# A change to a kernel

A Trainium2 kernel in raw Bass. Each change is traced through the code before it is run; then its result is given, and at the end why.

## The inputs

From the reference program:

~~~python
D_MODEL = 1024
BATCH = 1
SEQ = 512
DEPTH = 2
DEC_BATCH = 8
DEC_SEQ = 8
PAST_LEN = 4096
PAGE_SIZE = 128
N_A_LAYERS = DEPTH // 2
N_B_LAYERS = DEPTH - N_A_LAYERS
D_RNN = D_MODEL
RG_BLOCKS = 8
RG_BLOCK_W = D_RNN // RG_BLOCKS
CONV_W = 4
RG_C = 8.0
HEAD_DIM = 64
N_HEADS = D_MODEL // HEAD_DIM
N_KV_HEADS = 4
GROUP = N_HEADS // N_KV_HEADS
WINDOW = 128
ROPE_THETA = 10000.0
N_KEYS = 128
N_EXPERTS = N_KEYS * N_KEYS
PEER_HEADS = 8
PEER_TOPK = 16
D_KEY = 256
PEER_CHUNK = 128
EPS = 1e-6
kernel_name = 'yoco_rglru_swa_sink_peer_step'
_drawn_inputs = setup_inputs
def setup_inputs(seed: int = 0) -> dict:
    key = jax.random.key(seed)
    ks = jax.random.split(key, 32)
    f32 = jnp.float32
    def nrm(k, shape, scale):
        return jax.random.normal(k, shape, f32) * scale
    def gain(k, shape):
        return 1.0 + 0.02 * jax.random.normal(k, shape, f32)
    na, nb = N_A_LAYERS, N_B_LAYERS
    a0 = jax.random.uniform(ks[10], (na, D_RNN), f32, 0.9, 0.999)
    return {
        'x_prompt': nrm(ks[0], (BATCH, SEQ, D_MODEL), 1.0),
        'x_sample': nrm(ks[1], (DEC_BATCH, DEC_SEQ, D_MODEL), 1.0),
        'state_conv': nrm(ks[2], (na, DEC_BATCH, CONV_W - 1, D_RNN), 1.0),
        'state_h': nrm(ks[3], (na, DEC_BATCH, D_RNN), 0.5),
        'cache_k': nrm(ks[4], (DEC_BATCH, WINDOW, N_KV_HEADS, HEAD_DIM), 1.0),
        'cache_v': nrm(ks[5], (DEC_BATCH, WINDOW, N_KV_HEADS, HEAD_DIM), 1.0),
        'rg_norm': gain(ks[6], (na, D_MODEL)),
        'rg_w_in': nrm(ks[7], (na, D_MODEL, 2 * D_RNN), D_MODEL ** -0.5),
        'rg_conv_w': nrm(ks[8], (na, CONV_W, D_RNN), CONV_W ** -0.5),
        'rg_conv_b': nrm(ks[9], (na, D_RNN), 0.02),
        'rg_wa': nrm(ks[11], (na, RG_BLOCKS, RG_BLOCK_W, RG_BLOCK_W), RG_BLOCK_W ** -0.5),
        'rg_ba': nrm(ks[12], (na, D_RNN), 0.02),
        'rg_wx': nrm(ks[13], (na, RG_BLOCKS, RG_BLOCK_W, RG_BLOCK_W), RG_BLOCK_W ** -0.5),
        'rg_bx': nrm(ks[14], (na, D_RNN), 0.02),
        'rg_lambda': jnp.log(a0) - jnp.log1p(-a0),
        'rg_w_out': nrm(ks[15], (na, D_RNN, D_MODEL), D_RNN ** -0.5),
        'kv_norm': gain(ks[16], (D_MODEL,)),
        'w_kv': nrm(ks[17], (D_MODEL, 2 * N_KV_HEADS * HEAD_DIM), D_MODEL ** -0.5),
        'attn_norm': gain(ks[18], (nb, D_MODEL)),
        'w_q': nrm(ks[19], (nb, D_MODEL, N_HEADS * HEAD_DIM), D_MODEL ** -0.5),
        'sinks': nrm(ks[20], (nb, N_HEADS), 1.0),
        'w_o': nrm(ks[21], (nb, N_HEADS * HEAD_DIM, D_MODEL), (N_HEADS * HEAD_DIM) ** -0.5),
        'ffn_norm': gain(ks[22], (DEPTH, D_MODEL)),
        'peer_wq': nrm(ks[23], (DEPTH, D_MODEL, PEER_HEADS * D_KEY), D_MODEL ** -0.5),
        'peer_subkeys': nrm(ks[24], (DEPTH, 2, N_KEYS, D_KEY // 2), (D_KEY // 2) ** -0.5),
        'peer_u': nrm(ks[25], (DEPTH, N_EXPERTS, D_MODEL), D_MODEL ** -0.5),
        'peer_v': nrm(ks[26], (DEPTH, N_EXPERTS, D_MODEL), 0.1),
        'final_norm': gain(ks[27], (D_MODEL,)),
    }
def setup_inputs(seed=0):
    import zlib
    import numpy as np
    out = dict(_drawn_inputs(seed))
    spreads = {}
    factors = {'rg_ba': 8.0,
     'rg_bx': 7.859,
     'kv_norm': 2.856,
     'attn_norm': 8.0,
     'sinks': 12.006,
     'ffn_norm': 5.47,
     'final_norm': 9.624}
    for name, (base, spread) in spreads.items():
        noise = np.random.default_rng([zlib.crc32(name.encode()), seed]).standard_normal(out[name].shape)
        drawn = base * np.exp(spread * noise) if base else spread * noise
        out[name] = __import__('jax').numpy.asarray(drawn.astype(out[name].dtype))
    for name, factor in factors.items():
        out[name] = (out[name] * factor).astype(out[name].dtype)
    return out
~~~

## The kernel

This version passes the check below. Parts that the changes do not touch are left out, as marked.

~~~python
from contextlib import ExitStack
import concourse.bass as bass
from concourse import mybir
F32 = mybir.dt.float32
F32R = mybir.dt.float32r
U32 = mybir.dt.uint32
ALU = mybir.AluOpType
ACT = mybir.ActivationFunctionType
X = mybir.AxisListType.X
P = 128
D = 1024
NC = D // P
TP, NB, TS = 512, 8, 8
T = TP + NB * TS
H2 = T // 2
# ... lines 16 to 19 left out
WIN = 128
NQB = TP // WIN
PH, TOPK = 8, 16
KEYS = 128
DN = 384
# ... lines 25 to 27 left out
NA = KEYS * DN // TP
SMP = NB * TS
S0 = SMP
# ... lines 31 to 36 left out
PAIRS = sum(n * w for _, n, w in PAIR_ROWS)
C_ID, C_IOTA, C_FOLD = 0, P, 2 * P
C_COS = C_FOLD + SMP
# ... lines 40 to 43 left out
(N_RG, N_F0, N_KV, N_AT, N_F1, N_FIN) = (NC * i for i in range(6))
# ... lines 45 to 51 left out
P_SKS = P_SINK + NH
P_SK = P_SKS + 1
P_N = P_SK + 4 * KEYS
# ... lines 55 to 75 left out
(X_IN, X_OUT, X_F0, X_KV, X_AT, X_O, X_F1) = range(7)
# ... lines 77 to 101 left out
def groups_of(m):
    lo = min(int(max(0, m - GROUP0) * GROUPS_PER_TILE), DN // 4)
    hi = min(int(max(0, m + 1 - GROUP0) * GROUPS_PER_TILE), DN // 4)
    return range(lo, hi)
# ... lines 106 to 126 left out
        self.eng, self.sem, self.n = eng, sem, 0
    def did(self, ins):
        ins.then_inc(self.sem, 1)
        self.n += 1
    def settle(self):
        self.eng.wait_ge(self.sem, self.n)
class Span:
    def __init__(self, nc, at, end):
        self.nc, self.at, self.end = nc, at, end
    def take(self, name, shape, dt=F32):
        size = 4
        for n in shape[1:]:
            size *= n
        t = self.nc.alloc_sbuf_tensor_at(name, shape, dt, offset=self.at, align_bytes=32)
        self.at += -(-size // 32) * 32
        assert self.at <= self.end, (name, self.at, self.end)
        return t
SB_LO, SB_HI = 16512, 229344
def decoder(nc, xin, consts, params, wts, wv, stconv, kcT, kc, vc, uT, u, v,
            yT, convP, hOut, kNew, vNewP, vNewS, kKeep, vKeep, convS, gate_dram, s_dram):
    with ExitStack() as ctx:
        sems = {}
        def sem(name):
            if name not in sems:
                sems[name] = ctx.enter_context(nc.semaphore(name))
            return sems[name]
        ps = ctx.enter_context(nc.psum_tensor("ps", [P, 8, 512], F32))
        base = Span(nc, SB_LO, SB_HI)
# ... lines 155 to 161 stand in the diff
        keepP = base.take("keepP", [P, NC, CW - 1])
        keepS = base.take("keepS", [P, NC, NB, CW - 1])
        hlast = base.take("hlast", [P, NC, 1 + NB])
        raw_at = base.at
        raw = base.take("raw", [P, 4, NC, P])
        low = Span(nc, raw_at, SB_HI).take("low", [P, 4, NC, P], F32R)
        high = base.take("high", [P, 3, NC, P], F32R)
        x_at = base.at
        xh = base.take("xh", [P, NC, T], F32R)
        xl = base.take("xl", [P, NC, T], F32R)
        xn_at = base.at
        xn = base.take("xn", [P, NC, T])
        free_at = base.at
        ident = cst[:, C_ID:C_ID + P]
        iota = cst[:, C_IOTA:C_IOTA + P]
        fold = cst[:, C_FOLD:C_FOLD + SMP]
        st = Span(nc, free_at, SB_HI)
        gate = st.take("gate", [P, NC, T])
        xpre_at = st.at
        xpre = st.take("xpre", [P, NC, TP + CW - 1])
        xpreS = st.take("xpreS", [P, NC, NB, TS + CW - 1])
        dec = Span(nc, xpre_at, st.at).take("dec", [P, NC, T])
        out_at = st.at
        xc = st.take("xc", [P, NC, T])
        outR = Span(nc, out_at, st.at).take("outR", [P, OUTS, NC, P])
        outL = Span(nc, out_at, st.at).take("outL", [P, OUTS, NC, P], F32R)
# ... lines 188 to 192 left out
        st = Span(nc, x_at, xn_at)
# ... lines 194 to 196 left out
        st = Span(nc, free_at, SB_HI)
# ... lines 198 to 202 left out
        rot_at = st.at
        rot = st.take("rot", [P, 2, T])
        rc = st.take("rc", [P, 2, T])
        wv_at = st.at
        wv_sb = st.take("wv_sb", [P, NC, NKV * HD])
        st = Span(nc, rot_at, wv_at)
        pss = st.take("pss", [P, NB, WIN + TS])
        pssT = st.take("pssT", [P, NB, P])
# ... lines 211 to 217 stand in the diff
        rowsB = st.take("rowsB", [P, ROWS // 2, D])
        phid = st.take("phid", [P, S0 + S1])
# ... lines 220 to 225 left out
        top_at = st.at
# ... lines 227 to 236 left out
        gblk_at = st.at
        gblk = st.take("gblk", [P, 2, KEYS, GB])
        st = Span(nc, top_at, gblk_at)
        hotA = st.take("hotA", [P, HOTS, KEYS])
        hotB = st.take("hotB", [P, HOTS, KEYS])
        gt = Span(nc, top_at, gblk_at).take("gt", [P, 2, NGB, GE * GB])
        st = Span(nc, gblk_at, SB_HI)
# ... lines 244 to 248 left out
        st = Span(nc, gblk_at, SB_HI)
        raw2 = st.take("raw2", [P, 4, NC, P])
        low2 = Span(nc, gblk_at, SB_HI).take("low2", [P, 4, NC, P], F32R)
        hh = st.take("hh", [P, 3, DN], F32R)
        hl = st.take("hl", [P, 3, DN], F32R)
        rowsA = Span(nc, xn_at, free_at).take("rowsA", [P, ROWS // 2, D])
        st = Span(nc, x_at, xn_at)
# ... lines 256 to 265 left out
        def halves(lo):
            return ps[:, lo:lo + 2, 0:H2]
        def two(ap):
            return ap.rearrange("p (h t) -> p h t", h=2)
# ... lines 270 to 274 left out
            return ps[:, b:b + 2, :].rearrange("p b n -> p (b n)")
        v_tiles = v.rearrange("(l a b) d -> l a b d", l=2, b=KEYS)
        s_pairs = s_dram.rearrange("l a p n -> l (a p n)").rearrange("l (g p n) -> l g p n", p=P, n=2 * DN)
# ... lines 278 to 287 stand in the diff
            for h in range(2):
                spq.dma_start(xT[:, 4 * h:4 * h + 4], xin[:, 4 * h:4 * h + 4]).then_inc(sem(f"x_loaded{h}"), 16)
            spq.dma_start(prm[:, :], params).then_inc(sem("params_loaded"), 16)
            def load_weights(lo, hi):
                for w in range(lo, hi):
# ... lines 293 to 369 left out
            spq.dma_start(kNew, kR[:, :, TP - WIN:T]).then_inc(sem("out_done"), 16)
# ... lines 371 to 378 left out
            for c in range(0, NC, 2):
                spq.wait_ge(sem("y_ready"), c + 2)
                spq.dma_start(yT[:, c:c + 2], xn[:, c:c + 2]).then_inc(sem("out_done"), 16)
            spq.wait_ge(sem("states_out"), 48)
            spq.wait_ge(sem("out_done"), 16 * (3 + NC // 2))
        @block.gpsimd
# ... lines 385 to 390 stand in the diff
            def out_split(f):
                pool.wait_ge(sem("out_loaded"), 16 * OUTS)
                pool.tensor_copy(outH[:, f], outR[:, f]).then_inc(sem("out_high"), 1)
# ... lines 394 to 396 left out
            def gate_output(f):
# ... lines 398 to 402 left out
                pool.tensor_tensor(xn[:, f], rg[:, f], gate[:, f], ALU.mult).then_inc(sem("x_whole"), 1)
            def split_weights(lo, hi):
                for w in range(lo, hi):
                    if w == W_A:
                        pool.wait_ge(sem("pre_copied"), NC)
                        pool.wait_ge(sem("d_free"), NC)
                        pool.tensor_copy(keepP[:, :, :], xpre[:, :, TP:TP + CW - 1])
# ... lines 410 to 467 left out
            for l, (lo, hi) in enumerate(((0, W_K), (W_K, W_N))):
                split_weights(lo, hi)
# ... lines 470 to 472 left out
        def _(act):
            def square(s):
                if s > 1:
                    act.activation(eps[:, 1:2], eps[:, 0:1], ACT.Sqrt)
                if s in (2, 4):
# ... lines 478 to 480 left out
                    act.activation(xn[:, :, TP:T], xT[:, :, TP:T], ACT.Square).then_inc(sem("sq_ready"), 1)
                    for c in range(NC):
# ... lines 483 to 490 stand in the diff
                        act.wait_ge(sem("d_free"), (D_OUT, D_O)[s // 3] + c + 1)
                    elif c % 4 == 0:
                        act.wait_ge(sem(f"x_loaded{c // 4}"), 16)
                    act.activation(xn[:, c], xT[:, c], ACT.Square).then_inc(sem("sq_ready"), 1)
                    if s and c >= NC - 2:
                        high_weight(s // 3, c - NC + 2)
                if not s:
                    act.wait_ge(sem("ones_ready"), 1)
# ... lines 499 to 505 stand in the diff
                act.wait_ge(sem("tile_done"), tiles_made(w - 2))
                act.activation(high[:, w % 2], raw[:, w % 2], ACT.Copy).then_inc(sem("qh_ready"), 1)
            def split_x(k):
                for c in range(NC):
                    act.wait_ge(sem("x_whole"), k * NC + c + 1)
                    act.activation(xh[:, c], xn[:, c], ACT.Copy).then_inc(sem("xh_ready"), 1)
            def rg_lru():
                square(0)
                act.activation(sp[:, 0], prm[:, P_LAM:P_LAM + NC], ACT.Exp, scale=-1.0
# ... lines 515 to 518 left out
                act.wait_ge(sem("pad_ready"), 1)
                act.wait_ge(sem("st_loaded"), 16)
                for f in range(NC):
# ... lines 522 to 524 left out
                    act.activation(xpre[:, f, CW - 1:CW - 1 + H2], ps[:, b, 0:H2], ACT.Copy)
                    act.activation(xpre[:, f, CW - 1 + H2:CW - 1 + TP], ps[:, b + 1, 0:TP - H2], ACT.Copy
                                   ).then_inc(sem("pre_copied"), 1)
                    act.activation(xpreS[:, f, :, CW - 1:],
                                   ps[:, b + 1, TP - H2:H2].rearrange("p (b s) -> p b s", b=NB),
                                   ACT.Copy).then_inc(sem("d_free"), 1)
                def take_gate(f):
                    act.wait_ge(sem("tile_done"), D_GATE[f] + 1)
                    act.activation(two(gate[:, f]), halves(dbank(D_GATE[f])), ACT.Copy).then_inc(sem("d_free"), 1)
# ... lines 534 to 536 left out
                def gelu_late_gate(f):
                    act.wait_ge(sem("tile_done"), D_GATE[f] + 1)
                    act.activation(two(gate[:, f]), halves(dbank(D_GATE[f])), ACT.Gelu_apprx_tanh
                                   ).then_inc(sem("d_free"), 1)
                for k, (d0, dst, bias) in enumerate(((D_A, rg, P_BA), (D_X, ig, P_BX))):
                    take_gate(k)
                    for f in range(NC):
                        act.wait_ge(sem("tile_done"), d0 + f + 1)
                        act.activation(two(dst[:, f]), halves(dbank(d0 + f)), ACT.Sigmoid,
                                       bias=prm[:, bias + f:bias + f + 1]).then_inc(sem("d_free"), 1)
# ... lines 547 to 559 left out
                for f in range(NC):
                    act.wait_ge(sem("m2_ready"), f + 1)
                    act.activation(rg[:, f], rg[:, f], ACT.Sqrt, scale=-1.0).then_inc(sem("mult_ready"), 1)
# ... lines 563 to 568 left out
            def queries(l):
                d0 = (D_PQ0, D_PQ1)[l]
                def copy_scores(j):
# ... lines 572 to 575 left out
                    act.activation(sc[:, j % SCR].rearrange("p t k -> p (t k)"), ps[:, 4 + j % 2, 0:n], ACT.Copy)
                    act.activation(scL[:, j], ps[:, 4 + j % 2, n:], ACT.Copy).then_inc(sem("sc_copied"), 1)
                for f in range(2 * PH):
# ... lines 579 to 586 left out
                    act.activation(two(qT[:, f % 6]), halves(dbank(d0 + f)), ACT.Copy).then_inc(sem("d_free"), 1)
# ... lines 588 to 591 left out
            def high_tile(l, m):
# ... lines 593 to 600 left out
                act.activation(high[:, (m + 2) % 3], tile_raw(m), ACT.Copy).then_inc(sem("hi_ready"), 1)
            def hidden(l):
# ... lines 603 to 606 left out
                def copy_slots(t):
                    act.wait_ge(sem("turned"), after("turned", l, t + 1))
                    act.activation(slotT[:, :, t * P:(t + 1) * P],
                                   ps[:, TURN, 0:3 * P].rearrange("p (a t) -> p a t", a=3),
                                   ACT.Copy).then_inc(sem("slot_ready"), 1)
                def weigh_ones(g):
                    act.wait_ge(sem("ones_made"), after("ones_made", l, g + 1))
                    for i in range(4):
                        n, k = 4 * g + i, (4 * g + i) % HOTS
                        ins = act.activation(hotB[:, k], hotB[:, k], ACT.Copy, scale=slotT[:, 2, n:n + 1])
                    ins.then_inc(sem("hot"), 1)
                def copy_gates(g):
# ... lines 619 to 622 left out
                    act.activation(gblk[:, b % 2, :, g * 4 % GB:g * 4 % GB + 4],
                                   ps[:, 2 + g % 2, :].rearrange("p (t k) -> p k t", t=4),
                                   ACT.Copy).then_inc(sem("g_copied"), 1)
# ... lines 626 to 660 left out
            def output(l):
                def high_hidden(n):
# ... lines 663 to 665 left out
                    act.activation(hh[:, n % 3], sring[:, n // 2 % 4, n % 2], ACT.Copy
# ... lines 667 to 678 left out
                for c in (0, 2):
                    act.activation(ytok[:, c], wide(YC[c]), ACT.Copy).then_inc(sem("y_copied"), 1)
            def rope_shift(first_tile, n):
                for f in range(n):
# ... lines 683 to 686 left out
                    for q in range(4):
                        src = 32 * (q ^ 1)
                        ins = act.activation(two(rot[32 * q:32 * q + 32, d % 2]),
                                             ps[src:src + 32, dbank(d):dbank(d) + 2, 0:H2], ACT.Copy)
# ... lines 691 to 696 stand in the diff
                act.activation(vtok[0:NB * TS, 4], ps[0:NB * TS, 6, 0:NKV * HD], ACT.Copy
                               ).then_inc(sem("v_ready"), 1)
                act.wait_ge(sem("tile_done"), D_Q)
                split_x(X_AT)
                rope_shift(D_Q, NC)
                def exps(u):
                    p, m = pr[:, u % PRS], sm[:, u % PRS]
                    act.wait_ge(sem("pmax"), item_of(u) + 1)
                    for g in range(GRP):
                        act.activation(p[:, g], p[:, g], ACT.Exp, bias=m[:, 1, g:g + 1],
# ... lines 707 to 710 left out
                for u in range(UNITS):
# ... lines 712 to 714 left out
                    act.activation(prT[:, u % 2].rearrange("p (b j) k -> p b (j k)", b=2), ps[:, 2:4, :],
                                   ACT.Copy).then_inc(sem("prT_ready"), 1)
# ... lines 717 to 722 left out
                    if u == TURN_AT:
                        act.wait_ge(sem("sturn"), 1)
                        act.activation(pssT[:, :, :].rearrange("p (b j) k -> p b (j k)", b=2), ps[:, 2:4, :],
                                       ACT.Copy).then_inc(sem("pssT_ready"), 1)
                    if u == TURN_AT + 1:
                        act.wait_ge(sem("sturn"), 2)
                        act.activation(pssN[:, :, :].rearrange("p (b j) k -> p b (j k)", b=2), ps[0:TS, 2:4, :],
                                       ACT.Copy).then_inc(sem("pssT_ready"), 1)
# ... lines 731 to 743 left out
        def _(dve):
            chain = Chain(dve, sem("dve_chain"))
            def add_squares(s, c):
                dve.wait_ge(sem("sq_ready"), SQ[s] + c + 1)
                if c > 1:
                    dve.wait_ge(sem("sq_added"), SUMMED * SUM_AT[s] + c - 1)
# ... lines 750 to 766 stand in the diff
            def add_residual(d0, s):
                for f in range(NC):
                    dve.wait_ge(sem("tile_done"), d0 + f + 1)
                    dve.tensor_tensor(two(xT[:, f]), two(xT[:, f]), halves(dbank(d0 + f)), ALU.add
# ... lines 771 to 773 left out
            def rg_lru():
                dve.wait_ge(sem("params_loaded"), 16)
                norm_stats(0)
                norm_apply(N_RG, X_IN)
# ... lines 778 to 787 left out
                chain.did(dve.reciprocal(sp[:, 1], sp[:, 1]))
                chain.settle()
                chain.did(dve.tensor_tensor(sp[:, 2], sp[:, 2], sp[:, 0], ALU.mult))
                chain.settle()
                dve.scalar_tensor_tensor(sp[:, 3], sp[:, 2], -8.0, sp[:, 1], ALU.mult, ALU.mult
                                         ).then_inc(sem("softplus_step"), 1)
                for f in range(NC):
                    dve.wait_ge(sem("pre_copied"), f + 1)
                    dve.wait_ge(sem("d_free"), D_IN + f + 1)
                    outs = (xc[:, f, 0:TP], xc[:, f, TP:T].rearrange("p (b s) -> p b s", b=NB))
                    def tap(k):
                        return (xpre[:, f, k:k + TP], xpreS[:, f, :, k:k + TS])
                    for k in range(CW):
                        w = prm[:, P_CW + k * NC + f:P_CW + k * NC + f + 1]
                        for o, i in zip(outs, tap(k)):
                            if k == 0:
                                ins = dve.tensor_scalar(o, i, w, prm[:, P_CB + f:P_CB + f + 1],
                                                        ALU.mult, ALU.add)
                            else:
                                ins = dve.scalar_tensor_tensor(o, i, w, o, ALU.mult, ALU.add)
# ... lines 808 to 812 left out
                for f in range(NC):
                    dve.wait_ge(sem("d_free"), D_X + f + 1)
                    chain.did(dve.tensor_tensor(ig[:, f], ig[:, f], xc[:, f], ALU.mult))
                chain.settle()
                dve.memset(mark[:, :], 0.0).then_inc(sem("xc_used"), 1)
                for f in range(NC):
                    dve.wait_ge(sem("dec_ready"), f + 1)
                    chain.did(dve.tensor_tensor(xn[:, f], dec[:, f], dec[:, f], ALU.mult))
                chain.settle()
                starts = dec[:, :, TP:T].rearrange("p c (b s) -> p c b s", b=NB)[:, :, :, 0]
                bstarts = ig[:, :, TP:T].rearrange("p c (b s) -> p c b s", b=NB)[:, :, :, 0]
                chain.did(dve.tensor_tensor(ah0[:, :, :], starts,
                                            prm[:, P_H0:P_H0 + NC * NB].rearrange("p (c b) -> p c b", c=NC),
                                            ALU.mult))
                chain.settle()
                chain.did(dve.memset(starts, 0.0))
                for f in range(NC):
                    dve.wait_ge(sem("tanh_ready"), f + 1)
                    dve.scalar_tensor_tensor(rg[:, f], xn[:, f], 1.0, rg[:, f], ALU.add, ALU.mult
                                             ).then_inc(sem("m2_ready"), 1)
                lag = 5
                for f in range(NC + lag):
                    if f < NC:
                        dve.wait_ge(sem("mult_ready"), f + 1)
                        chain.did(dve.tensor_tensor(ig[:, f], ig[:, f], rg[:, f], ALU.mult))
                    if f >= lag:
                        low_half(X_OUT, f - lag)
                    if f < NC:
# ... lines 841 to 843 left out
                        dve.tensor_tensor_scan(rg[:, f], dec[:, f], ig[:, f], 0.0, ALU.mult, ALU.add
                                               ).then_inc(sem("scanned"), 1)
                dve.wait_ge(sem("scanned"), NC)
                chain.did(dve.tensor_copy(hlast[:, :, 0:1], rg[:, :, TP - 1:TP]))
                dve.tensor_copy(hlast[:, :, 1:1 + NB],
                                rg[:, :, TP:T].rearrange("p c (b s) -> p c b s", b=NB)[:, :, :, TS - 1]
# ... lines 850 to 884 left out
            def stage1_samples(l, q):
                def scores(a):
                    return ps[:, SCS, a * KEYS:(a + 1) * KEYS]
                best, at = svS[:, 2 * q:2 * q + 2], siS[:, 2 * q:2 * q + 2]
# ... lines 889 to 892 left out
                for a in range(2):
                    chain.did(dve.max_index(at[:, a, 0:8], best[:, a, 0:8], scores(a)))
# ... lines 895 to 900 left out
                for a in range(2):
                    chain.did(dve.max_index(at[:, a, 8:16], best[:, a, 8:16], scS2[:, a]))
                chain.settle()
            def experts(l):
                rows_done = 0
                def dots(n):
                    nonlocal rows_done
                    for k in range(rows_done, min(rows_done + n, GATH)):
                        c = k % (S0 + S1)
                        row = row_slot(k)
                        if k == S0 + S1:
                            dve.wait_ge(sem("phid_ready"), after("phid_ready", l, 1))
                            chain.did(dve.tensor_tensor(phid[:, 0:S0], phid[:, 0:S0], pgate[:, 0:S0], ALU.mult))
                            chain.settle()
                        if k == S0 + S1 + S0:
                            dve.wait_ge(sem("phid_ready"), after("phid_ready", l, 2))
                            chain.did(dve.tensor_tensor(phid[:, S0:], phid[:, S0:], pgate[:, S0:], ALU.mult))
# ... lines 918 to 921 left out
                        if k < S0 + S1:
                            if k == 0:
                                dve.wait_ge(sem("xs_done"), after("xs_done", l, 1))
                            dve.scalar_tensor_tensor(row, row, 1.0, wide(XS0 if k < S0 else XS1), ALU.mult, ALU.mult,
# ... lines 926 to 936 left out
                def best_pairs(svt, sit, nh, g, ex, ia, ib, free=None, between=None):
# ... lines 938 to 943 left out
                    at = 0
# ... lines 945 to 1012 left out
                    for a in range(2):
                        chain.did(dve.tensor_tensor(
                            eq[a], eq[a], f4[:, :, a].unsqueeze(2).broadcast_to([P, nh, TOPK, TOPK]),
                            ALU.mult))
# ... lines 1017 to 1022 left out
                def take_rows(lo, ns, ia, ib):
                    chain.did(dve.tensor_scalar(ia, ia, float(KEYS), float(l * KEYS * KEYS), ALU.mult, ALU.add))
                    chain.settle()
                    dve.tensor_tensor(pick[:, lo:lo + ns], ia, ib, ALU.add).then_inc(sem("picked"), 1)
                def normalise(n, nh, ex):
# ... lines 1028 to 1030 left out
                    chain.did(dve.reciprocal(exs[:, 1, 0:nh], exs[:, 0, 0:nh]))
                    chain.settle()
                    return dve.tensor_tensor(ex, ex, exs[:, 1, 0:nh].unsqueeze(2).broadcast_to([P, nh, TOPK]),
                                             ALU.mult)
# ... lines 1035 to 1059 left out
                def gate_hidden(n):
# ... lines 1061 to 1066 left out
                    dve.tensor_tensor(hb, hb, gt[:, n // GE % 2, :, n % GE * GB:(n % GE + 1) * GB], ALU.mult
# ... lines 1068 to 1128 left out
                dve.tensor_tensor(xT[:, :, TP:T], xT[:, :, TP:T], ps[:, ACC, :].rearrange("p (c t) -> p c t", c=NC),
                                  ALU.add).then_inc(sem("y_added"), 1)
                for k in range(NC):
                    dve.wait_ge(sem("y_turned"), after("y_turned", l, k + 1))
                    dve.tensor_tensor(xT[:, k, 0:TP], xT[:, k, 0:TP], ps[:, (2, 3, 0, 1)[k % 4], :], ALU.add
# ... lines 1134 to 1136 left out
            def rope(d0, n, dst):
                for f in range(n):
# ... lines 1139 to 1141 left out
                    chain.did(dve.tensor_tensor(rot[:, r], rot[:, r], atc[:, C_SIN - C_COS:C_SIN - C_COS + T], ALU.mult))
                    dve.tensor_tensor(two(rc[:, r]), halves(dbank(d)), two(atc[:, 0:T]), ALU.mult
# ... lines 1144 to 1149 left out
            def attention():
                dve.wait_ge(sem("atc_loaded"), 16)
                norm_stats(2)
                norm_apply(N_KV, X_KV)
                rope(D_K, 2, kR)
                dve.wait_ge(sem("roped"), 2)
# ... lines 1156 to 1162 stand in the diff
                                ).then_inc(sem("qS_ready"), 1)
                ob = xn
                dve.wait_ge(sem("tile_done"), D_O)
                def scale_max(k, u):
                    n, kv = divmod(u, NKV)
                    p, m = pr[:, u % PRS], sm[:, u % PRS]
                    lo = 0 if n else WIN
                    w = 2 * WIN - lo
# ... lines 1171 to 1173 left out
                    chain.did(dve.scalar_tensor_tensor(
                        p[:, :, lo:], sbank(k).rearrange("p b (g k) -> p (b g) k", g=2)[:, :, lo:],
                        HD ** -0.5, atc[:, C_MP - C_COS + lo:C_MP - C_COS + 2 * WIN].unsqueeze(1).broadcast_to([P, GRP, w]),
                        ALU.mult, ALU.add))
# ... lines 1178 to 1182 left out
                    sk = prm[:, P_SINK + kv * GRP:P_SINK + (kv + 1) * GRP]
                    chain.did(dve.tensor_tensor(m[:, 0, 0:GRP], m[:, 0, 0:GRP], sk, ALU.max))
                    chain.settle()
                    chain.did(dve.tensor_scalar(m[:, 1, 0:GRP], m[:, 0, 0:GRP], -1.0, None, ALU.mult))
# ... lines 1187 to 1189 left out
                def normalise(u):
# ... lines 1191 to 1194 left out
                    chain.did(dve.reciprocal(m[:, 5, 0:GRP], m[:, 4, 0:GRP]))
                    chain.settle()
                    dve.tensor_tensor(p, p, m[:, 5, 0:GRP].unsqueeze(2).broadcast_to([P, GRP, 2 * WIN]),
                                      ALU.mult).then_inc(sem("p_ready"), 1)
# ... lines 1199 to 1208 left out
                def sample_scale(k, h):
                    dve.wait_ge(sem("p_scores"), k + 1)
                    chain.did(dve.scalar_tensor_tensor(
# ... lines 1212 to 1214 left out
                        ALU.mult, ALU.add))
                    chain.settle()
                    dve.memset(mark[:, :], 0.0).then_inc(sem("pmax"), 1)
                def sample_max():
                    chain.did(dve.tensor_reduce(smS[:, 0], pss[:, :, :], X, ALU.max))
                    chain.settle()
                    chain.did(dve.tensor_scalar(smS[:, 0], smS[:, 0], prm[:, P_SKS:P_SKS + 1], None, ALU.max))
                    chain.settle()
                    chain.did(dve.tensor_scalar(smS[:, 3], smS[:, 0], -1.0, prm[:, P_SKS:P_SKS + 1], ALU.mult, ALU.add))
# ... lines 1224 to 1227 left out
                def sample_normalise():
# ... lines 1229 to 1233 left out
                    chain.did(dve.reciprocal(smS[:, 5], smS[:, 4]))
                    chain.settle()
                    dve.tensor_tensor(pss[:, :, :], pss[:, :, :],
                                      smS[:, 5].unsqueeze(2).broadcast_to([P, NB, WIN + TS]), ALU.mult
                                      ).then_inc(sem("s_ready"), 1)
                def sample_keep(bb):
                    dve.wait_ge(sem("s_out"), bb + 1)
                    for g in range(GRP):
                        e = g % 2
                        ins = dve.tensor_copy(
                            ob[e * HD:(e + 1) * HD, :, TP:T].rearrange("p (k c) (b s) -> p c b k s", k=NKV, b=NB)
# ... lines 1245 to 1280 left out
            for l, (s, off) in enumerate(((1, N_F0), (3, N_F1))):
# ... lines 1282 to 1284 left out
                norm_apply(off, (X_F0, X_F1)[l])
                experts(l)
            norm_stats(4)
# ... lines 1288 to 1293 stand in the diff
                    chunks = range(NC)
                else:
                    pe.wait_ge(sem("sq_added"), SUMMED * (SUM_AT[s] + 1))
                    chunks = (0, NC - 2, NC - 1)
# ... lines 1298 to 1307 stand in the diff
                    pe.wait_ge(sem("d_free"), d - 1)
                a, b = high[:, w % 2], low[:, 2 + w % 2]
                for c in range(NC):
                    if xk is not None:
                        pe.wait_ge(sem("xl_ready"), xk * NC + c + 1)
                    for j, (m, x) in enumerate(((a, xh), (a, xl), (b, xh))):
                        for h in range(2):
                            ins = pe.matmul(ps[:, dbank(d) + h, 0:H2], m[:, c], x[:, c, h * H2:(h + 1) * H2],
# ... lines 1316 to 1320 left out
            def rg_gates(w, d0):
                pe.wait_ge(sem(f"w_loaded{w % 2}"), 16 * loads_made(w))
                for f in range(NC):
# ... lines 1324 to 1326 left out
                    for h in range(2):
                        ins = pe.matmul(ps[:, dbank(d) + h, 0:H2], raw[:, w % 2, f],
                                        xc[:, f, h * H2:(h + 1) * H2], start=True, stop=True)
                    ins.then_inc(sem("tile_done"), 1)
# ... lines 1331 to 1341 stand in the diff
                    for f in range(OUTS):
                        for j, (w, x) in enumerate(((outH, xh), (outH, xl), (outL, xh))):
                            for h in range(2):
                                ins = pe.matmul(ps[:, dbank(D_OUT + f) + h, 0:H2], w[:, f, c],
                                                x[:, c, h * H2:(h + 1) * H2],
# ... lines 1347 to 1351 left out
            def experts(l):
                w0, d0 = (W_PQ0, W_PQ1)[l], (D_PQ0, D_PQ1)[l]
                def scores(j):
# ... lines 1355 to 1357 left out
                    sk = prm[:, P_SK + (2 * l + j % 2) * KEYS:P_SK + (2 * l + j % 2 + 1) * KEYS]
# ... lines 1359 to 1362 left out
                def sample_scores(q):
                    if q:
                        pe.wait_ge(sem("scS_read"), after("scS_read", l, q))
                    for j in range(4 * q, 4 * q + 4):
                        e, a = j // 2 % 2, j % 2
                        sk = prm[:, P_SK + (2 * l + a) * KEYS:P_SK + (2 * l + a + 1) * KEYS]
                        ins = pe.matmul(ps[e * SMP:(e + 1) * SMP, SCS, a * KEYS:(a + 1) * KEYS],
                                        qT[:, j % 6, TP:T], sk, start=True, stop=True)
# ... lines 1371 to 1381 left out
                def sparse_x():
                    for e in range(2):
                        for c in range(NC):
                            pe.matmul(ps[e * SMP:(e + 1) * SMP, XS0 + c // 4, (c % 4) * P:(c % 4 + 1) * P],
                                      xn[:, c, TP:T], ident, start=True, stop=True)
                    pe.wait_ge(sem("sc_copied"), after("sc_copied", l, 2 * PH))
                    for c in range(NC):
                        ins = pe.matmul(ps[:, XS1 + c // 4, (c % 4) * P:(c % 4 + 1) * P],
                                        xn[:, c, DN:TP], ident, start=True, stop=True)
# ... lines 1391 to 1409 left out
                def down(n):
# ... lines 1411 to 1425 left out
                                ins = pe.matmul(ps[:, YC[c] + d, :], h[:, n % 3, c * P:(c + 1) * P],
                                                w[:, d * 512:(d + 1) * 512], start=(n == 0 and i == 0),
                                                stop=(n == KEYS - 1 and i == 2))
# ... lines 1429 to 1435 stand in the diff
                    for c in range(NC):
                        ins = pe.matmul(ps[:, ACC, c * SMP:(c + 1) * SMP], accS0[:, c * P:(c + 1) * P], fold,
                                        start=True, stop=True)
                    ins.then_inc(sem("fold_done"), 1)
                    for k in range(NC):
# ... lines 1441 to 1444 left out
                            ins = pe.transpose(ps[:, (2, 3, 0, 1)[k % 4], c * P:(c + 1) * P], src, ident)
                        ins.then_inc(sem("y_turned"), 1)
# ... lines 1447 to 1459 stand in the diff
                for f in range(2 * PH):
                    project_tile(w0 + f, d0 + f, None if f else (X_F0, X_F1)[l])
# ... lines 1462 to 1477 left out
                    down(n)
                residual()
# ... lines 1480 to 1491 stand in the diff
                def scores(k, u):
                    n, kv = divmod(u, NKV)
                    ks = max(0, n - 1) * WIN
                    lo = 0 if n else WIN
                    for g in range(GRP):
                        ins = pe.matmul(sbank(k)[:, g // 2, (g % 2) * 256 + lo:(g % 2 + 1) * 256],
# ... lines 1498 to 1500 left out
                def sample_scores(k, h):
# ... lines 1502 to 1504 left out
                    for b in range(4 * h, 4 * h + 4):
                        for kv in range(NKV):
# ... lines 1507 to 1509 left out
                            ins = pe.matmul(o[:, WIN:], q, kR[:, kv, TP + b * TS:TP + (b + 1) * TS],
# ... lines 1511 to 1587 left out
def _shape_constants():
# ... lines 1589 to 1593 left out
    inv = np.float32(10000.0) ** (-np.arange(half, dtype=np.float32) / np.float32(half))
    pos = np.concatenate([np.arange(TP), np.tile(4096 + np.arange(TS), NB)]).astype(np.float32)
    ang = (inv[:, None] * pos[None, :]).astype(np.float32).astype(np.float64)
# ... lines 1597 to 1606 left out
    c[:, C_FOLD:C_FOLD + SMP] = np.tile(np.eye(SMP), (2, 1))
    return c
def kernel(**inputs):
# ... lines 1610 to 1618 left out
    xin = np.concatenate([a["x_prompt"].reshape(TP, D), a["x_sample"].reshape(NB * TS, D)])
# ... lines 1620 to 1628 left out
        np.broadcast_to(sinks, (P, NH)), np.repeat(sinks, TS).reshape(P, 1), subkeys], axis=1)
# ... lines 1630 to 1670 left out
~~~

## The check

Each version is built for the chip and then run in the instruction-level simulator with its race detector on. The run must end, and the outputs must be finite and agree with the reference within bounds. A version can fail by a data race, a semaphore race, a deadlock, NaN or inf, wrong values, a read of memory that it has not written, or a refusal by the build. The simulator fills memory that was never written with NaN and refuses most reads of bytes that still belong to an earlier tile.

## Change 1, to the kernel above

~~~diff
--- before.py
+++ after.py
@@ -155,7 +155,8 @@
         xT = base.take("xT", [P, NC, T])
         cst = base.take("cst", [P, C_COS])
         prm = base.take("prm", [P, P_N])
-        rinv = base.take("rinv", [P, T])
+        rq = base.take("rq", [P, T // 4])
+        pickq = base.take("pickq", [P, 4, P])
         ones = base.take("ones", [P, P])
         mark = base.take("mark", [P, 1])
         eps = base.take("eps", [P, 2])
@@ -211,7 +212,9 @@
         st = Span(nc, wv_at, SB_HI)
         pssN = st.take("pssN", [TS, NB, P])
         prT = st.take("prT", [P, 2, 2 * GRP, P])
+        pr_at = st.at
         pr = st.take("pr", [P, PRS, GRP, 2 * WIN])
+        rinv = Span(nc, pr_at, SB_HI).take("rinv", [P, T])
         sm = st.take("sm", [P, PRS, 6, NB])
         smS = st.take("smS", [P, 6, NB])
         st = Span(nc, free_at, SB_HI)
@@ -278,10 +281,12 @@
         XS0, XS1, YC = 2, 4, (2, 4, 0)
         ACC, SCS, TURN, IOTA = 6, 6, 6, 7
         OUT, OUTS_B = 6, 7
-        SUM, SUMS = 4, 7
+        SUM, RINV, WARM = 6, 4, 7
         iotaP = ps[:, IOTA, 0:KEYS]
         keyP = ps[:, IOTA, KEYS:KEYS + 2 * PH * TOPK]
         sbP = ps[:, IOTA, KEYS + 2 * PH * TOPK:]
+        def quarter(bank, q, lo, hi):
+            return ps[32 * q:32 * q + 32, bank, lo:hi]
         block = ctx.enter_context(nc.Block())
         @block.sync
         def _(spq):
@@ -385,6 +390,11 @@
         def _(pool):
             pool.memset(eps[:, 0:1], EPS)
             pool.memset(ones[:, :], 1.0 / D).then_inc(sem("ones_ready"), 1)
+            pool.memset(pickq[:, :, :], 0.0).then_inc(sem("pick_cleared"), 1)
+            pool.wait_ge(sem("pick_cleared"), 1)
+            for q in range(4):
+                pool.memset(pickq[32 * q:32 * q + 1, q], 1.0).then_inc(sem("pick_ready"), 1)
+                pool.wait_ge(sem("pick_ready"), q + 1)
             pool.memset(xpre[:, :, 0:CW - 1], 0.0).then_inc(sem("pad_ready"), 1)
             pool.dma_start(xpreS[:, :, :, 0:CW - 1].rearrange("p c b k -> p (c b) k"), stconv
                            ).then_inc(sem("st_loaded"), 16)
@@ -483,8 +493,7 @@
                         act.wait_ge(sem("y_added"), after("y_added", l, c + 2))
                         act.activation(xn[:, c, 0:TP], xT[:, c, 0:TP], ACT.Square).then_inc(sem("sq_ready"), 1)
                     act.wait_ge(sem("sum_done"), s + 1)
-                    act.activation(rinv[:, TP:T], ps[:, SUMS, 0:SMP], ACT.Sqrt, bias=eps[:, 0:1])
-                    act.activation(rinv[:, 0:TP], ps[:, SUM, :], ACT.Sqrt, bias=eps[:, 0:1]).then_inc(sem("rms_ready"), 1)
+                    act.activation(rq[:, :], ps[:, SUM, 0:T // 4], ACT.Sqrt, bias=eps[:, 0:1]).then_inc(sem("rms_ready"), 1)
                     return
                 for c in range(NC):
                     if s:
@@ -499,7 +508,7 @@
                     act.activation(eps[:, 1:2], eps[:, 0:1], ACT.Sqrt)
                     act.wait_ge(sem("params_loaded"), 16)
                 act.wait_ge(sem("sum_done"), s + 1)
-                act.activation(two(rinv[:, :]), halves(4), ACT.Sqrt, bias=eps[:, 0:1]).then_inc(sem("rms_ready"), 1)
+                act.activation(rq[:, :], ps[:, SUM, 0:T // 4], ACT.Sqrt, bias=eps[:, 0:1]).then_inc(sem("rms_ready"), 1)
             def high_weight(l, f):
                 w = (W_PQ0, W_PQ1)[l] + f
                 act.wait_ge(sem(f"w_loaded{w % 2}"), 16 * loads_made(w))
@@ -691,6 +700,7 @@
                     ins.then_inc(sem("rot_ready"), 1)
             def attention():
                 split_x(X_KV)
+                act.activation(two(rinv[:, :]), halves(RINV), ACT.Copy).then_inc(sem("rinv_kept"), 1)
                 rope_shift(D_K, 2)
                 act.wait_ge(sem("v_done"), 1)
                 act.activation(vtok[:, 0:4].rearrange("p (b t) n -> p b (t n)", b=2), ps[:, 4:6, :], ACT.Copy)
@@ -750,17 +760,18 @@
                 dve.tensor_tensor(xn[:, 0], xn[:, 0], xn[:, c], ALU.add).then_inc(sem("sq_added"), 1)
             def norm_stats(s):
                 dve.wait_ge(sem("rms_ready"), s + 1)
-                chain.did(dve.reciprocal(rinv[:, :], rinv[:, :]))
-                chain.settle()
+                dve.reciprocal(rq[:, :], rq[:, :]).then_inc(sem("rq_ready"), 1)
+                dve.wait_ge(sem("rinv_ready"), s + 1)
             def low_half(k, c):
                 dve.wait_ge(sem("xh_ready"), k * NC + c + 1)
                 dve.tensor_tensor(xl[:, c], xn[:, c], xh[:, c].bitcast(F32), ALU.subtract
                                   ).then_inc(sem("xl_ready"), 1)
-            def norm_apply(off, k, lag=2):
+            def norm_apply(off, k, lag=2, inv=None):
+                inv = halves(RINV) if inv is None else two(inv)
                 for c in range(NC + lag):
                     if c < NC:
-                        dve.scalar_tensor_tensor(xn[:, c], xT[:, c], prm[:, off + c:off + c + 1],
-                                                 rinv[:, :], ALU.mult, ALU.mult
+                        dve.scalar_tensor_tensor(two(xn[:, c]), two(xT[:, c]), prm[:, off + c:off + c + 1],
+                                                 inv, ALU.mult, ALU.mult
                                                  ).then_inc(sem("x_whole" if k is not None else "y_ready"), 1)
                     if k is not None and c >= lag:
                         low_half(k, c - lag)
@@ -1156,7 +1167,8 @@
                 dve.wait_ge(sem("tile_done"), D_Q)
                 dve.wait_ge(sem("v_done"), 1)
                 dve.memset(mark[:, :], 0.0).then_inc(sem("k_ready"), 2)
-                norm_apply(N_AT, X_AT)
+                dve.wait_ge(sem("rinv_kept"), 1)
+                norm_apply(N_AT, X_AT, inv=rinv[:, :])
                 rope(D_Q, NC, qR)
                 dve.wait_ge(sem("roped"), 2 + NC)
                 dve.tensor_copy(qS[:, :, :, :], qR[:, :, TP:T].rearrange("p h (b s) -> p b h s", b=NB)
@@ -1288,6 +1300,33 @@
             norm_apply(N_FIN, None)
         @block.tensor
         def _(pe):
+            def keep_warm(n, bank):
+                for _ in range(n):
+                    pe.matmul(ps[:, bank, :], ones[:, :], prm[:, P_SK:P_SK + 4 * KEYS], start=True, stop=True)
+            def spread(s):
+                if s == 0:
+                    pe.wait_ge(sem("pick_ready"), 4)
+                    pe.wait_ge(sem("params_loaded"), 16)
+                if s < 4:
+                    keep_warm(1, WARM)
+                pe.wait_ge(sem("rq_ready"), s + 1)
+                if s in (2, 4):
+                    n = TP // 4
+                    parts = [(q, 0, n, q * n) for q in range(4)] + [
+                        (q, n, n + SMP // 4, TP + q * SMP // 4) for q in range(4)]
+                else:
+                    parts = [(q, 0, T // 4, q * T // 4) for q in range(4)]
+                for q, lo, hi, t in parts:
+                    cut = min(max(H2 - t, 0), hi - lo)
+                    for a, b in ((lo, lo + cut), (lo + cut, hi)):
+                        if a < b:
+                            at = t + a - lo
+                            o = at % H2
+                            ins = pe.matmul(ps[:, RINV + at // H2, o:o + b - a], pickq[:, q], rq[:, a:b],
+                                            start=True, stop=True)
+                ins.then_inc(sem("rinv_ready"), 1)
+                if s < 4:
+                    keep_warm(2, WARM)
             def sum_squares(s):
                 if s == 0:
                     pe.wait_ge(sem("ones_ready"), 1)
@@ -1298,10 +1337,11 @@
                 for c in chunks:
                     if c or not s:
                         pe.wait_ge(sem("sq_ready"), SQ[s] + c + 1)
-                    for h in range(2):
-                        ins = pe.matmul(ps[:, 4 + h, 0:H2], ones[:, :], xn[:, c, h * H2:(h + 1) * H2],
-                                        start=(c == 0), stop=(c == NC - 1))
+                    for q in range(4):
+                        ins = pe.matmul(quarter(SUM, q, 0, T // 4), ones[:, 0:32],
+                                        xn[:, c, q * T // 4:(q + 1) * T // 4], start=(c == 0), stop=(c == NC - 1))
                 ins.then_inc(sem("sum_done"), 1)
+                spread(s)
             def project_tile(w, d, xk=None):
                 pe.wait_ge(sem("w_split"), splits_made(w))
                 if d >= 2:
@@ -1331,11 +1371,14 @@
             def inputs():
                 project(W_IN, D_IN, NC, X_IN)
                 for f in range(NC):
+                    if f == 6:
+                        keep_warm(2, 6)
                     project_tile(W_GATE[f], D_GATE[f])
                     if f < 2:
                         rg_gates((W_A, W_X)[f], (D_A, D_X)[f])
             def outputs():
                 pe.wait_ge(sem("d_free"), D_OUT)
+                keep_warm(2, 6)
                 pe.wait_ge(sem("out_split"), OUTS)
                 for c in range(NC):
                     pe.wait_ge(sem("xl_ready"), X_OUT * NC + c + 1)
@@ -1429,7 +1472,10 @@
                     ins.then_inc(sem("mm_done"), 1)
                 def prompt_sum(c):
                     pe.wait_ge(sem("sq_ready"), SQ[2 * l + 2] + c + 2)
-                    return pe.matmul(ps[:, SUM, :], ones[:, :], xn[:, c, 0:TP], start=(c == 0), stop=(c == NC - 1))
+                    for q in range(4):
+                        ins = pe.matmul(quarter(SUM, q, 0, TP // 4), ones[:, 0:32],
+                                        xn[:, c, q * TP // 4:(q + 1) * TP // 4], start=(c == 0), stop=(c == NC - 1))
+                    return ins
                 def residual():
                     pe.wait_ge(sem("y_copied"), after("y_copied", l, 3))
                     pe.wait_ge(sem("a_copied"), after("a_copied", l, 1))
@@ -1447,13 +1493,16 @@
                         if k == 4:
                             pe.wait_ge(sem("sq_ready"), SQ[2 * l + 2] + 1)
                             for c in range(NC):
-                                pe.matmul(ps[:, SUMS, 0:SMP], ones[:, :], xn[:, c, TP:T],
-                                          start=(c == 0), stop=(c == NC - 1))
+                                for q in range(4):
+                                    pe.matmul(quarter(SUM, q, TP // 4, T // 4), ones[:, 0:32],
+                                              xn[:, c, TP + q * SMP // 4:TP + (q + 1) * SMP // 4],
+                                              start=(c == 0), stop=(c == NC - 1))
                         if k >= 5:
                             prompt_sum(k - 5)
                     for c in range(NC - 5, NC):
                         ins = prompt_sum(c)
                     ins.then_inc(sem("sum_done"), 1)
+                    spread(2 * l + 2)
                 if l == 0:
                     pe.wait_ge(sem("consts_loaded"), 16)
                 pe.matmul(iotaP, ident, iota, start=True, stop=True).then_inc(sem("iota_ready"), 1)
@@ -1480,12 +1529,14 @@
             def attention():
                 project(W_K, D_K, 2, X_KV)
                 pe.wait_ge(sem("wv_loaded"), 16)
+                pe.wait_ge(sem("rinv_kept"), 1)
                 for t in range(TT):
                     m = min(P, T - t * P)
                     for c in range(NC):
                         ins = pe.matmul(ps[0:m, 4 + t // 2, (t % 2) * 256:(t % 2 + 1) * 256],
                                         xn[:, c, t * P:t * P + m], wv_sb[:, c], start=(c == 0), stop=(c == NC - 1))
                 ins.then_inc(sem("v_done"), 1)
+                keep_warm(2, WARM)
                 project(W_Q, D_Q, NC, X_AT)
                 pe.wait_ge(sem("roped"), 2 + NC)
                 pe.wait_ge(sem("v_ready"), 1)
~~~

### Trace

1. Hunks, in order.
 - Base: `rinv` (2304 B) is replaced by `rq` [P,144] (576 B) and `pickq` [P,4,P] (2048 B).
 - Attention span: `rinv` becomes an overlay at `pr_at`.
 - Constants: `SUM, RINV, WARM = 6, 4, 7`, plus `quarter`.
 - Pool: clears `pickq` and sets row 32q of block q; semaphores `pick_cleared`, `pick_ready`.
 - ACT `square`: one Sqrt from bank 6 into `rq`, for both branches.
 - ACT attention: copies banks 4-5 to `rinv`, incrementing `rinv_kept`.
 - DVE: reciprocal of `rq` (`rq_ready`), wait on `rinv_ready`; `norm_apply` reads PSUM, or `rinv` for N_AT.
 - PE: `keep_warm`, `spread`, column-tiled `sum_squares`, warm-ups on banks 6 and 7, quartered `prompt_sum` and sample sums, a wait on `rinv_kept` before the v matmuls.

2. Space. The base grows by 2624 - 2304 = 320 B, and every span starting at `free_at` moves by that. The expert sizes (`ROWS`, `GB`, `HOTS`) are in left-out lines, so the total cannot be formed. In the attention span `pssN` takes 4096 B and `prT` 8192 B, so `pr_at = wv_at + 12288`. `wv_sb` ends at `wv_at + 8192`, so `rinv` misses it. At 2304 B it also fits inside one `pr` unit of 4*256*4 = 4096 B.

3. `pickq`. Pool clears it, waits for `pick_cleared`, then writes partitions 0, 32, 64, 96 with a wait after each. PE waits for `pick_ready` 4 before its first use. Block q holds ones in row 32q only, so the matmul output at every partition is `rq[32q, n]`. The zero rows multiply other rows of `rq`, so those must be finite. The sums fill all four quadrants, columns 0..143, so all 128 rows of `rq` are finite.

4. `sum_squares`, s = 0. H2 = 288, T//4 = 144. For c = 0, q = 0..3 write partitions 0-31, 32-63, 64-95, 96-127 of bank 6 with start; c = 7 ends them. Do interleaved starts clear each other's bits? The Trainium skill's PSUM page says that a zero region is bank × quadrants written, so each quarter has its own. M = 32 output at 0/32/64/96 is a legal column tile, and all tiles use K = 128, so no two row tiles meet in the bank.

5. Residual sums, s = 2 and 4. At k = 4 the sample sums run c = 0..7 into columns 128..143. From k = 5 `prompt_sum(0)` writes columns 0..127 with start in the same bank and quadrants. Does that start damage the sample sums? It clears bits, not data, and the sample group had its last matmul earlier in PE order. No sample matmul follows, so nothing is overwritten. Prompt c = 1..7 then accumulate normally.

6. Bank 6 is also ACC. DVE reads `ps[:, ACC, :]` in the add that increments `y_added`. The sample matmuls wait for `SQ[2l+2] + 1`, the increment of the ACT square of `xT[:, :, TP:T]`. The wait ahead of that square is in left-out lines, but the square needs the added values, as it did before. Bank 7 (old `SUMS`) was already written at this same k = 4 point.

7. `spread` arithmetic. s = 0: q0 goes to bank 4 at 0..143, q1 to bank 4 at 144..287, q2 to bank 5 at 0..143, q3 to bank 5 at 144..287. s = 2: q0 is 0..127, q1 is 128..255; q2 has t = 256, cut = 32, so 32 columns go to bank 4 at 256..287 and 96 to bank 5 at 0..95; q3 is bank 5 at 96..223. Samples q land at 224 + 16q, ending at 288. Every column of `halves(RINV)` is written once, none crosses a bank, and none accumulates.

8. `rq` lifetime. ACT writes, `rms_ready`; DVE inverts in place, `rq_ready`; PE reads, `rinv_ready`. The next ACT write waits for `sum_done` s + 2, raised by a PE matmul issued after the spread matmuls; the Trainium skill's TensorE page states that matmuls complete in program order. WAR closes. Counts: each s from 0 to 4 raises `rinv_ready` once, so `s + 1` matches.

9. Banks 4-5 as live storage. Who overwrites them during `norm_apply`? In the experts, score matmuls use 4 + j%2, after `project_tile(w0, ...)`, which for f = 0 waits for `xl_ready` of all eight chunks. The last low half needs `xh_ready` 8, which needs `x_whole` 8, hence all eight PSUM reads are done. In the RG phase the warm-ups go to banks 7 and 6; `dbank` is left out, but its two-slot wait `d_free, d - 1` and the score banks 4/5 used alongside projections point to banks 0-3 for the tiles of `project_tile`; those of `rg_gates` come only after all eight chunks. Before s = 2, `residual` waits for `y_copied` 3, so YC banks are free.

10. KV/attention. `split_x(X_KV)` waits for `x_whole` of all chunks, so DVE has finished reading banks 4-5 when ACT copies them: no ACT/DVE bank collision. PE writes v into banks 4, 5, 6 only after `rinv_kept`. DVE waits for `rinv_kept` before `norm_apply(N_AT, ...)`. Does a `pr` write catch `rinv` still being read? DVE's N_AT reads raise `x_whole`; ACT, PE and `tile_done` at D_O, on which DVE waits before `scale_max`, follow from it. Earlier expert data at `pr_at` drained before `y_added`, on which the s = 2 squares wait, as far as printed lines show.

11. Warm-ups. `keep_warm` reads `ones` and 512 columns of `prm`; `params_loaded` is waited in `spread(0)`, which precedes all. Bank 7 at s = 1 or 3 precedes `pe.matmul(iotaP, ...)` on the same engine; the printed experts lines hold no `sum_squares` between iota and the projections, and the call itself is left out. After v, bank 7 has only PE users until attention outputs. Bank 6 in `inputs` and `outputs`: ACT's `rq` Sqrt is ordered before PE by `rq_ready`, and ACT's reads of the `rg_gates` tiles by the `d_free` waits. These hold.

12. Deadlock. PE now blocks in `spread(s)` for `rq_ready`. At s = 2 DVE waits for `atc_loaded` first, but that wait already stood before `norm_apply(N_KV, ...)`, on which the next projection depends, so no new cycle arises from it. ACT's Sqrt needs only `sum_done`, raised before `spread`. At the v wait, ACT's copy needs only `x_whole`, and DVE's `norm_apply` needs only `xh_ready`. No cycle.

13. Operand legality. `scalar_tensor_tensor` has `xT` in SBUF and `inv` in PSUM, only one PSUM input, all of shape [P,2,288]. ACT reads and writes fp32. Pool touches only SBUF. These are allowed.

14. Weighing. No fault was followed to a failure. The remaining risk is the 320 B growth in spans that cannot be summed, and the left-out ordering around the `rinv` overlay. The riskiest new access is the live inverse in banks 4-5 during attention, closed by `pe.wait_ge(sem("rinv_kept"), 1)`. Forecast: the version passes.

Verdict before the run: it passes the check (chance of passing: 80 in 100).

### Result

The version passed the check. It also gave the right result on a Trainium2 chip.

## Why change 1 passed

A near version failed with a data race:

~~~text
RaceCondition: Serialization hazard (Pool instruction with Q7 core 0 writing SBUF partitions 32-47 then Pool instruction with Q7 core 2 writing SBUF partitions 32-47): the earlier instruction is Pool instruction #9 and engine Pool is only synchronized with Pool instructions through #7 when the current instruction issues; two Q7 cores both reading, or both writing, the same 16 SBUF partitions at the same time can corrupt data and hang the Pool engine (seen on trn2 hardware). Make the Pool engine wait for the earlier instruction's completion before it issues the current one.
Earlier instruction:
[cut]
~~~

From that version to this one:

~~~diff
--- before.py
+++ after.py
@@ -395,4 +395,5 @@
             for q in range(4):
                 pool.memset(pickq[32 * q:32 * q + 1, q], 1.0).then_inc(sem("pick_ready"), 1)
+                pool.wait_ge(sem("pick_ready"), q + 1)
             pool.memset(xpre[:, :, 0:CW - 1], 0.0).then_inc(sem("pad_ready"), 1)
             pool.dma_start(xpreS[:, :, :, 0:CW - 1].rearrange("p c b k -> p (c b) k"), stconv
~~~

The place most likely to break is the Pool start-up. `pool.memset(pickq[32 * q:32 * q + 1, q], 1.0)` starts at partition 32q, and a Pool compute instruction counts its Q7 cores from its operand's start partition, so core 0 does each of the four writes. The next Pool instruction, the memset of `xpre[:, :, 0:CW - 1]`, starts at partition 0, so there core 2 serves partitions 32-47. The buffers differ, but the 16 partitions are the same.

The rule that two cores must not write the same 16 partitions at once comes from the message. The GPSIMD page adds that consecutive Pool instructions are not a barrier between cores.

In this version `pool.wait_ge(sem("pick_ready"), q + 1)` makes Pool wait for each memset. Its last trip waits for 4, so all four are complete before the `xpre` memset. The full `pickq` clear is held in the same way by `pool.wait_ge(sem("pick_cleared"), 1)`.

The near version differs only by lacking the `pick_ready` wait in the loop. Its message, core 0 then core 2 on partitions 32-47, fits the q = 1 memset followed by the `xpre` memset. It is the first pair in the printed Pool code that fits: only the q = 1 memset starts at partition 32, and the `xpre` memset is the next one that starts at partition 0. The message as printed gives the numbers #9 and #7 but no operand. The version with the wait also gave the right result on the chip.

The trace in hindsight. The forecast was right, but the real risk was only touched. Step 3 noted "with a wait after each" and never asked why Pool needs it. It treated the writes as data for PE, and the `xpre` memset that follows was not examined. Step 13 closed Pool with "Pool touches only SBUF" without the core hazard. Step 14 named banks 4-5 as riskiest.

Steps 2, 6, 9, 10 and 11 lean partly on left-out lines: the span sizes, the wait ahead of the sample square, `dbank`, earlier data under `rinv`, and later users of bank 7. The pass settles for the simulator the doubts about the 320 B growth and the `rinv` overlay.

To carry over. When a change adds Pool writes that start at a partition other than 0, map each to Q7 cores from its own start and check that a completion wait or an explicit drain separates it from other Pool instructions in which another core writes the same 16 partitions, even in a different buffer.
